# A change to a kernel

A Trainium2 kernel in Tile. Each change is traced through the code before it is run; then its result is given, and at the end why.

## The inputs

From the reference program:

~~~python
D_MODEL = 1024
BATCH = 1
SEQ = 1024
DEPTH = 1
CTX_LEN = 256
GRID_W = 64
W_LRU = 1024
LRU_HEADS = 16
LRU_HEAD_DIM = W_LRU // LRU_HEADS
CONV_W = 4
LRU_C = 8.0
W_FFT = 512
FFT_GROUPS = 4
FFT_GROUP_DIM = W_FFT // FFT_GROUPS
W_POOL = 512
POOL_WINDOWS = (2, 4, 8, 16)
POOL_GROUPS = len(POOL_WINDOWS)
POOL_GROUP_DIM = W_POOL // POOL_GROUPS
N_BRANCH = 3
IN_COLS = 2 * W_LRU + 2 * W_FFT + 2 * W_POOL + N_BRANCH * D_MODEL
SPLIT_POINTS = tuple(int(v) for v in np.cumsum([W_LRU, W_LRU, W_FFT, W_FFT, W_POOL, W_POOL]))
RMS_EPS = 1e-6
POS_BASE = 10000.0
kernel_name = "hybrid_rglru_fourier_pool_dit"
_first_inputs = setup_inputs
_narrow_inputs = setup_inputs
~~~

The reference program's inputs, by name, type and shape:

~~~text
x: float32 [1, 1024, 1024]
c: float32 [1, 1024]
ctx: float32 [1, 256, 1024]
c_ctx: float32 [1024]
norm_g: float32 [1, 1024]
ada_w: float32 [1, 1024, 3072]
ada_b: float32 [1, 3072]
w_in: float32 [1, 1024, 7168]
conv_w: float32 [1, 4, 1024]
conv_b: float32 [1, 1024]
lru_wa: float32 [1, 2, 16, 64, 64]
lru_ba: float32 [1, 2, 1024]
lru_wx: float32 [1, 2, 16, 64, 64]
lru_bx: float32 [1, 2, 1024]
lru_lam: float32 [1, 2, 1024]
fft_w: float32 [1, 4, 128, 128]
pool_w: float32 [1, 4, 128, 128]
pool_scale: float32 [1, 512]
proj_a: float32 [1, 1024, 1024]
proj_b: float32 [1, 512, 1024]
proj_c: float32 [1, 512, 1024]
w_out: float32 [1, 1024, 1024]
final_g: float32 [1024]
~~~

## The kernel

This version passes the check below. Parts that the changes do not touch are left out, as marked.

~~~python
from contextlib import ExitStack
import concourse.bass as bass
import concourse.tile as tile
from concourse import mybir
from concourse._compat import with_exitstack
F32 = mybir.dt.float32
F32R = mybir.dt.float32r
AF = mybir.ActivationFunctionType
ALU = mybir.AluOpType
D = 1024
T = 1024
TC = 256
NK = 8
HALF = 512
EPS = 1e-6
WINS = (2, 4, 8, 16)
O_NG, O_AB, O_CW, O_CB, O_BA, O_BX, O_LAM, O_PS = 0, 8, 32, 64, 72, 88, 104, 120
N_SMALL = 124
B_ULRU, B_ZLRU, B_UF, B_ZF, B_UP, B_ZP, B_G = 0, 8, 16, 20, 24, 28, 32
@with_exitstack
def tile_hybrid_mixer(
    ctx: ExitStack,
    tc: tile.TileContext,
    xT: bass.AP,
    cT: bass.AP,
    cc: bass.AP,
    ada: bass.AP,
    w_in: bass.AP,
    bdw: bass.AP,
# ... lines 30 to 45 left out
):
    nc = tc.nc
    V, S, G, PE, SP = nc.vector, nc.scalar, nc.gpsimd, nc.tensor, nc.sync
    const = ctx.enter_context(tc.tile_pool(name="const", bufs=1))
    p4 = ctx.enter_context(tc.tile_pool(name="p4", bufs=37))
    p5 = ctx.enter_context(tc.tile_pool(name="p5", bufs=9))
    p2 = ctx.enter_context(tc.tile_pool(name="p2", bufs=4))
    p1 = ctx.enter_context(tc.tile_pool(name="p1", bufs=2))
    pacc = ctx.enter_context(tc.tile_pool(name="pacc", bufs=3, space=bass.MemoryType.PSUM))
    psm = ctx.enter_context(tc.tile_pool(name="psm", bufs=2, space=bass.MemoryType.PSUM))
    def f4(name, shape=(128, 1024)):
        return p4.tile(list(shape), F32, tag="t4", name=name)
    def f5(name, n=1280):
        return p5.tile([128, n], F32, tag="t5", name=name)
    def f2(name, shape=(128, 512)):
        return p2.tile(list(shape), F32, tag="t2", name=name)
    def r4(name, shape=(128, 1024)):
        return p4.tile(list(shape), F32R, tag="t4", name=name)
    def r5(name, n=1280):
        return p5.tile([128, n], F32R, tag="t5", name=name)
    def r2(name, shape=(128, 512)):
        return p2.tile(list(shape), F32R, tag="t2", name=name)
    def acc(name):
        return pacc.tile([128, 1024], F32, tag="acc", name=name)
    def sm(name):
        return psm.tile([128, 512], F32, tag="sm", name=name)
    def f(t):
        return t.bitcast(F32)
    def act(o, i, func=AF.Identity, **kw):
        S.activation(out=o, in_=i, func=func, **kw)
    def tt(o, a, b, op):
        V.tensor_tensor(o, a, b, op=op)
    def stt(o, a, s, b, op0, op1, **kw):
        V.scalar_tensor_tensor(o, a, s, b, op0=op0, op1=op1, **kw)
    def dump(name, ap):
        if dbg is not None and name in dbg:
            SP.dma_start(out=dbg[name], in_=ap)
    def split(hi, lo, src, eng="act", low="dve"):
        if eng == "act":
            S.copy(hi, src)
        elif eng == "pool":
            G.tensor_scalar(hi, src, 1.0, 0.0, op0=ALU.mult, op1=ALU.add)
        else:
            V.tensor_copy(hi, src)
        (G if low == "pool" else V).tensor_tensor(lo, src, f(hi), op=ALU.subtract)
    class Weight:
        def __init__(self, name, src, shape=(128, NK, 128), two=False):
            self.name, self.shape, self.two = name, shape, two
            self.raw = (f2 if two else f4)(name + "_f", shape)
            SP.dma_start(out=self.raw, in_=src)
        def mk(self):
            mk = r2 if self.two else r4
            self.hi, self.lo = mk(self.name + "_h", self.shape), mk(self.name + "_l", self.shape)
            return self.hi
        def low(self):
            tt(self.lo, self.raw, f(self.hi), ALU.subtract)
            self.raw = None
        def ready(self, eng="act", low="dve"):
            if self.raw is not None:
                self.mk()
                split(self.hi, self.lo, self.raw, eng, low)
                self.raw = None
            return self
    class Queue:
        AHEAD = 2
        def __init__(self, items):
            self.items, self.made, self.pos = items, [], 0
        def load(self, n):
            while len(self.made) < min(n, len(self.items)):
                key, src, shape, two = self.items[len(self.made)]
                self.made.append((key, Weight(key, src, shape, two)))
        def start(self):
            self.load(self.AHEAD)
        def get(self, key):
            for k, w in self.made:
                if k == key:
                    return w
            raise KeyError(key)
        def take(self, key, eng="act", ahead=1):
            assert self.items[self.pos][0] == key, (key, self.items[self.pos][0])
            self.load(self.pos + 1 + max(self.AHEAD, ahead))
            w = self.made[self.pos][1].ready(eng)
            for n in range(ahead):
                if self.pos + 1 + n < len(self.made):
                    self.made[self.pos + 1 + n][1].ready(eng)
            self.made[self.pos] = (key, None)
            self.pos += 1
            return w
    def mm3(o, pairs, first=True, last=True):
        n = len(pairs)
        for i, (wh, wl, xh, xl) in enumerate(pairs):
            PE.matmul(out=o, lhsT=wl, rhs=xh, start=first and i == 0, stop=False)
            PE.matmul(out=o, lhsT=wh, rhs=xl, start=False, stop=False)
            PE.matmul(out=o, lhsT=wh, rhs=xh, start=False, stop=last and i == n - 1)
    sml = const.tile([128, N_SMALL], F32, name="sml")
    pos = const.tile([128, 320], F32, name="pos")
    ones = const.tile([128, 128], F32, name="ones")
    edge = const.tile([128, 26], F32, name="edge")
    eps = const.tile([128, 1], F32, name="eps")
    sc = const.tile([128, 160], F32, name="sc")
    b1 = sc[:, 0:8]
    gsc = [sc[:, 8:16], sc[:, 16:24]]
    shc = [sc[:, 24:32], sc[:, 32:40]]
    gtc = sc[:, 40:48]
    c8 = sc[:, 48:64]
    c4 = sc[:, 64:80]
    tmp = [sc[:, 80 + 16 * i:96 + 16 * i] for i in range(4)]
    rss = sc[:, 144:160]
    hh = [None] * NK
    hl = [None] * NK
    ch = [None] * 2
    cl = [None] * 2
    def hs(k, h):
        sl = slice(h * HALF, (h + 1) * HALF)
        return hh[k][:, sl], hl[k][:, sl]
    def proj_half(o, w, h, ks=range(NK), **kw):
        mm3(o[:, h * HALF:(h + 1) * HALF],
            [(w.hi[:, k, :], w.lo[:, k, :]) + hs(k, h) for k in ks], **kw)
    def in_block(b):
        return w_in[b]
    KK = (128, NK, 128)
    def item(key):
# ... lines 168 to 170 left out
                return key, in_block(b + int(key[-1])), KK, False
        n = int(key[-1])
        if key[:-1] == "bd":
            return key, bdw[n], (128, 4, 128), True
        if key[:-1] == "pa":
            return key, pa[n], KK, False
        if key[:-1] == "pb":
            return key, pb[n], (128, 4, 128), True
        return key, pc[n], KK, False
    seq = ("u1 z2 z3 z4 bd0 g0 bd1 u2 z5 bd2 u3 z6 bd3 u4 z7 bd4 u5 g1 bd5 u6 g2 bd6 u7 g3 bd7 g4 "
           "g5 pa0 pa1 g6 pa2 g7 pa3 pa4 pa5 pa6 pa7 "
           "UF0 UF1 ZF0 UF2 ZF1 UF3 ZF2 UP3 ZF3 UP2 UP1 UP0 ZP3 ZP2 ZP1 ZP0 "
           "h0 pb0 h1 pb1 h2 pb2 h3 pb3 h4 pb4 h5 pb5 h6 pb6 h7 pb7 i0 i1 i2 i3 i4 i5 i6 i7 "
           "pc0 pc1 pc2 pc3").split()
    queue = Queue([item(k) for k in seq])
    with tc.manual_schedule():
        later = []
        def flush():
            todo = later[:]
            later.clear()
            for t in todo:
                t()
        V.memset(eps, EPS)
        warm = p2.tile([128, 512], F32, tag="t2", name="warm")
        G.memset(warm, 0.5)
        G.memset(ones, 1.0)
        act(rss[:, 0:1], eps, AF.Exp)
        SP.dma_start(out=sml, in_=small)
        SP.dma_start(out=pos, in_=k_pos)
        xt = [f4(f"x{k}") for k in range(NK)]
        ada_t = {}
        def load_ada(k):
            for n in (8 + k, k):
                ada_t[n] = f5(f"ada{n}", 1024) if n in (14, 15) else f4(f"ada{n}")
                SP.dma_start(out=ada_t[n], in_=ada[n])
        sb = [f5("sb0", 1024), f5("sb1", 1024)]
        wt = {}
        for k in range(NK):
            SP.dma_start(out=xt[k], in_=xT[k])
        SP.dma_start(out=sb[0], in_=cc[0:1, :].to_broadcast([128, 1024]))
        load_ada(0)
        wt["u0"] = Weight("wu0", in_block(B_ULRU))
        load_ada(1)
        wt["z0"] = Weight("wz0", in_block(B_ZLRU))
        load_ada(2)
        wt["z1"] = Weight("wz1", in_block(B_ZLRU + 1))
        load_ada(3)
        SP.dma_start(out=sb[1], in_=cc[1:2, :].to_broadcast([128, 1024]))
        load_ada(4)
        cx = []
        def add_pos(k, h0=0, h1=2):
            n = HALF // 64
            v = xt[k][:, h0 * HALF:h1 * HALF].rearrange("p (r c) -> p r c", c=64)
            m = (h1 - h0) * n
            if k < 4:
                e = pos[:, k * 16 + h0 * n:k * 16 + h1 * n].unsqueeze(2).to_broadcast([128, m, 64])
            else:
                e = pos[:, 64 + (k - 4) * 64:64 + (k - 3) * 64].unsqueeze(1).to_broadcast([128, m, 64])
            V.tensor_tensor(v, v, e, op=ALU.add)
        rstd = f5("rstd", 1024)
        junk = f5("junk", 1024)
        junkg = [f5("junkg0", 1024), f5("junkg1", 1024)]
        pre_ps = acc("warm")
        H = [slice(0, HALF), slice(HALF, T)]
        FULL = slice(0, T)
        def warm_up(n):
            for _ in range(n):
                PE.matmul(out=pre_ps[:, 0:512], lhsT=warm[:, 0:128], rhs=warm, start=True, stop=True)
        def rstd_part(vs, pss):
            for v, ps in zip(vs, pss):
                act(v, ps, AF.Ln, scale=1.0 / D, bias=eps)
            for v in vs:
                act(v, v, AF.Exp, scale=-0.5)
        def dot_v(t, v, dst):
            stt(junk, t, 1.0, sb[v], ALU.mult, ALU.mult, accum_out=dst)
        def dot_g(t, v, dst):
            G.tensor_tensor(junkg[0], t, sb[v], op=ALU.mult)
            j = junkg[0]
            later.append(lambda: act(j, j, accum_out=dst))
            junkg.reverse()
        def fix(k, v):
            stt(gsc[v][:, k:k + 1], gsc[v][:, k:k + 1], b1[:, k:k + 1], sml[:, O_NG + k:O_NG + k + 1],
                ALU.add, ALU.mult)
            tt(shc[v][:, k:k + 1], shc[v][:, k:k + 1], sml[:, O_AB + k:O_AB + k + 1], ALU.add)
        def mod(k):
            dot_v(ada_t[8 + k], 0, gsc[0][:, k:k + 1])
            dot_v(ada_t[k], 0, shc[0][:, k:k + 1])
            fix(k, 0)
        def xr(k, sl, eng):
            eng.tensor_tensor(xt[k][:, sl], xt[k][:, sl], rstd[:, sl], op=ALU.mult)
        def h_hi(k, sl):
            v = xt[k][:, sl]
            act(hh[k][:, sl], v, bias=shc[0][:, k:k + 1], scale=gsc[0][:, k:k + 1])
            act(v, v, bias=shc[0][:, k:k + 1], scale=gsc[0][:, k:k + 1])
        def h_lo(k, sl):
            tt(hl[k][:, sl], xt[k][:, sl], f(hh[k])[:, sl], ALU.subtract)
        def wave(k, names):
            for n in range(3):
                for nm in names:
                    w, o = wt[nm], pacc_t[nm]
                    for h in range(2):
                        PE.matmul(out=o[:, H[h]], lhsT=(w.lo if n == 1 else w.hi)[:, k, :], rhs=hs(k, h)[n // 2],
                                  start=k == 0 and n == 0, stop=k == NK - 1 and n == 2)
        def new_h(k):
            hh[k], hl[k] = r4(f"hh{k}"), r4(f"hl{k}")
        def ctx_dot(m, eng):
            k, is_sh = m // 2, m % 2
            eng(ada_t.pop(k if is_sh else 8 + k), 1, (shc if is_sh else gsc)[1][:, k:k + 1])
        lam = sml[:, O_LAM:O_LAM + 16]
        t0, t1, t2, t3 = tmp
        def decay():
            V.tensor_scalar(t0, lam, -1.0, 0.0, op0=ALU.mult, op1=ALU.add)
            tt(t1, t0, lam, ALU.min)
            act(t1, t1, AF.Exp)
            V.tensor_scalar(t0, t0, 0.0, 0.0, op0=ALU.max, op1=ALU.add)
            V.tensor_scalar(t2, t1, 2.0, 0.0, op0=ALU.add, op1=ALU.add)
            V.reciprocal(t2, t2)
            tt(t1, t1, t2, ALU.mult)
            tt(t2, t1, t1, ALU.mult)
            V.tensor_scalar(t3, t2, 1.0 / 15, 0.0, op0=ALU.mult, op1=ALU.add)
            for n in (13, 11, 9, 7, 5, 3):
                stt(t3, t3, 1.0 / n, t2, ALU.add, ALU.mult)
            stt(t3, t3, 1.0, t1, ALU.add, ALU.mult)
            stt(t0, t3, 2.0, t0, ALU.mult, ALU.add)
            V.tensor_scalar(c8, t0, -8.0, 0.0, op0=ALU.mult, op1=ALU.add)
            V.tensor_scalar(c4, t0, 4.0, 0.0, op0=ALU.mult, op1=ALU.add)
        decay()
        V.tensor_scalar(b1, sml[:, O_AB + 8:O_AB + 16], 1.0, 0.0, op0=ALU.add, op1=ALU.add)
        act(rss[:, 0:1], eps, AF.Silu)
        ps = [sm("ss0"), sm("ss1")]
        warm_up(9)
        sq = {}
        def sum_sq(k, h):
            PE.matmul(out=ps[h], lhsT=ones, rhs=sq[k][:, H[h]], start=k == 0, stop=k == NK - 1)
        for k in range(NK):
            sq[k] = f4(f"sq{k}")
            if k == NK - 1:
                for h in range(2):
                    add_pos(k, h, h + 1)
                    act(sq[k][:, H[h]], xt[k][:, H[h]], AF.Square)
                    sum_sq(k, h)
                break
            add_pos(k)
            act(sq[k], xt[k], AF.Square)
            if k in (3, 5):
                G.tensor_tensor(sq[k], sq[k], sq[k - 1], op=ALU.add)
            for n in {0: (0,), 1: (1,), 6: (3, 6, 5)}.get(k, ()):
                for h in range(2):
                    sum_sq(n, h)
        act(sb[0], sb[0], AF.Silu)
        act(rss[:, 0:1], eps, AF.Ln)
        mod(0)
        V.tensor_copy(wt["u0"].mk(), wt["u0"].raw)
        wt["u0"].low()
        mod(1)
        rstd_part([rstd[:, H[0]], rstd[:, H[1]]], ps)
        warm_up(5)
        new_h(0)
        wt["z0"].ready("pool", "pool")
        for h in range(2):
            xr(0, H[h], V)
            h_hi(0, H[h])
        xr(1, FULL, V)
        xr(2, FULL, G)
        wt["z1"].ready("pool", "pool")
        for k in range(3, NK):
            xr(k, FULL, G)
        for h in range(2):
            h_lo(0, H[h])
        pacc_t = {"u0": acc("u0"), "z0": acc("z0"), "z1": acc("z1")}
        wave(0, ("u0", "z0"))
        new_h(1)
        h_hi(1, FULL)
        mod(2)
        h_lo(1, FULL)
        wave(1, ("u0", "z0"))
        wave(0, ("z1",))
        wave(1, ("z1",))
        act(sb[1], sb[1], AF.Silu)
        load_ada(5)
        dots = list(range(16))
        for k in range(2, NK):
            if k + 4 < NK:
                load_ada(k + 4)
            if k == 4:
                for i in range(2):
                    cx.append(f4(f"cx{i}", (128, 4, TC)))
                    SP.dma_start(out=cx[i], in_=cT[i])
            if k == 5:
                queue.start()
            if k == 7:
                queue.get("u1").ready()
            new_h(k)
            h_hi(k, FULL)
            if k < NK - 1:
                mod(k + 1)
            h_lo(k, FULL)
            if k >= 4:
                flush()
                ctx_dot(dots.pop(0), dot_g)
                if k % 2:
                    ctx_dot(dots.pop(0), dot_v)
            if k < NK - 1:
                wave(k, ("u0", "z0", "z1"))
            else:
                for nm in ("z0", "z1", "u0"):
                    wave(k, (nm,))
        for nm in ("z0", "z1"):
            wt.pop(nm)
        def ctx_norm():
            psc = sm("ssc")
            for i in range(2):
                sq = junk if i == 0 else junkg[0]
                act(sq, cx[i].rearrange("p k t -> p (k t)"), AF.Square)
                for k in range(4):
                    PE.matmul(out=psc[:, 0:TC], lhsT=ones, rhs=sq[:, k * TC:(k + 1) * TC],
                              start=i == 0 and k == 0, stop=i == 1 and k == 3)
            rc = rstd[:, 0:TC]
            rstd_part([rc], [psc[:, 0:TC]])
            for k in range(NK):
                fix(k, 1)
            for i in range(2):
                ch[i], cl[i] = r4(f"ch{i}", (128, 4, TC)), r4(f"cl{i}", (128, 4, TC))
                for k in range(4):
                    kk = 4 * i + k
                    v = cx[i][:, k, :]
                    stt(v, v, gsc[1][:, kk:kk + 1], rc, ALU.mult, ALU.mult)
                    act(ch[i][:, k, :], v, bias=shc[1][:, kk:kk + 1])
                    stt(cl[i][:, k, :], v, shc[1][:, kk:kk + 1], f(ch[i])[:, k, :], ALU.add, ALU.subtract)
        A = {}
        def U(j, eng="pool"):
            w = wt[f"u{j}"] = queue.take(f"u{j}", eng, ahead=2)
            pacc_t[f"u{j}"] = acc(f"u{j}")
            for h in range(2):
                proj_half(pacc_t[f"u{j}"], w, h)
        def C(j):
            w = wt.pop(f"u{j}")
            o = pacc_t[f"c{j}"] = sm(f"c{j}")
            mm3(o[:, 0:TC], [(w.hi[:, k, :], w.lo[:, k, :], ch[k // 4][:, k % 4, :], cl[k // 4][:, k % 4, :])
                             for k in range(NK)])
        def Z(j, eng="pool"):
            w = queue.take(f"z{j}", eng)
            pacc_t[f"z{j}"] = acc(f"z{j}")
            for h in range(2):
                proj_half(pacc_t[f"z{j}"], w, h)
        def ZA(j):
            A["sz", j] = f4(f"sz{j}")
            act(A["sz", j], pacc_t.pop(f"z{j}"), AF.Silu)
        def conv(j, o, ps, n):
            cw = lambda i: sml[:, O_CW + i * 8 + j:O_CW + i * 8 + j + 1]
            act(o, ps[:, 0:n], bias=sml[:, O_CB + j:O_CB + j + 1], scale=cw(2))
            stt(o[:, 2:n], ps[:, 0:n - 2], cw(0), o[:, 2:n], ALU.mult, ALU.add)
            stt(o[:, 1:n], ps[:, 0:n - 1], cw(1), o[:, 1:n], ALU.mult, ALU.add)
            stt(o[:, 0:n - 1], ps[:, 1:n], cw(3), o[:, 0:n - 1], ALU.mult, ALU.add)
        def CVL(j):
            xc = A["xc", j] = f5(f"xc{j}")
            conv(j, xc[:, TC:], pacc_t.pop(f"u{j}"), T)
        def CVC(j):
            xc = A["xc", j]
            conv(j, xc[:, 0:TC], pacc_t.pop(f"c{j}"), TC)
            xh, xl = A["xh", j], A["xl", j] = r5(f"xh{j}"), r5(f"xl{j}")
            split(xh, xl, xc, "dve")
        def CV(j):
            CVL(j)
            CVC(j)
        def BD(j):
            w = queue.take(f"bd{j}", "pool", ahead=2 if j == 7 else 1)
            xh, xl = A.pop(("xh", j)), A.pop(("xl", j))
            small_ps = None
            for m, (dr, kind) in enumerate(((0, "r"), (0, "i"), (1, "r"), (1, "i"))):
                o = acc(f"bd{j}_{m}")
                if m % 2 == 0:
                    small_ps = sm(f"bdc{j}_{m}")
                oc = small_ps[:, (m % 2) * TC:(m % 2 + 1) * TC]
                for lo, hi, dst in ((TC, TC + HALF, o[:, 0:HALF]), (TC + HALF, TC + T, o[:, HALF:T]), (0, TC, oc)):
                    mm3(dst, [(w.hi[:, m, :], w.lo[:, m, :], xh[:, lo:hi], xl[:, lo:hi])])
                g = A[kind, j, dr] = f5(f"{kind}{j}_{dr}")
                bcol = (O_BA if kind == "r" else O_BX) + dr * 8 + j
                bias = sml[:, bcol:bcol + 1]
                lat = g[:, TC:] if dr == 0 else g[:, 0:T]
                cxt = g[:, 0:TC] if dr == 0 else g[:, T:]
                act(lat, o, AF.Sigmoid, bias=bias)
                act(cxt, oc, AF.Sigmoid, bias=bias)
        def IX(j):
            xc = A.pop(("xc", j))
            i0, i1 = A["i", j, 0], A["i", j, 1]
            G.tensor_tensor(i0, i0, xc, op=ALU.mult)
            G.tensor_tensor(i1[:, 0:T], i1[:, 0:T], xc[:, TC:], op=ALU.mult)
            G.tensor_tensor(i1[:, T:], i1[:, T:], xc[:, 0:TC], op=ALU.mult)
        def EXP(j):
            for dr in range(2):
                a = A["a", j, dr] = f5(f"a{j}_{dr}")
                r = A["r", j, dr]
                act(a, r, AF.Exp, scale=c8[:, dr * 8 + j:dr * 8 + j + 1])
                act(r, r, AF.Tanh, scale=c4[:, dr * 8 + j:dr * 8 + j + 1])
        def SQ(j):
            for dr in range(2):
                r = A["r", j, dr]
                act(r, r, AF.Sqrt)
        def BB(j, dr):
            a, r, i = A["a", j, dr], A["r", j, dr], A["i", j, dr]
            stt(r, a, 1.0, r, ALU.add, ALU.mult)
            tt(r, r, i, ALU.mult)
        def SCAN(j, dr):
            a, b, o = A.pop(("a", j, dr)), A.pop(("r", j, dr)), A["i", j, dr]
            if dr:
                a, b, o = a[:, ::-1], b[:, ::-1], o[:, ::-1]
            V.tensor_tensor_scan(o, a, b, 0.0, op0=ALU.mult, op1=ALU.add)
        def Y(j):
            y = A["y", j] = f4(f"y{j}")
            tt(y, A.pop(("i", j, 0))[:, TC:], A.pop(("i", j, 1))[:, 0:T], ALU.add)
            tt(y, y, A.pop(("sz", j)), ALU.mult)
        gate = {}
        def gate_evac(b, d):
            def e(o):
                gate[b, d] = f5(f"g{b}_{d}", 1024) if b == 0 and d >= 5 else f4(f"g{b}_{d}")
                act(gate[b, d], o, AF.Sigmoid)
            return e
        def P(key, evac, eng="act"):
            w = queue.take(key, eng)
            o = acc(key)
            for h in range(2):
                proj_half(o, w, h)
            flush()
            evac(o)
        ZA(0)
        U(1, "act")
        ZA(1)
        for _ in range(3):
            ctx_dot(dots.pop(), dot_v)
        CVL(0)
        Z(2, "act")
        flush()
        while dots:
            if len(dots) % 3 == 2:
                ctx_dot(dots.pop(0), dot_g)
            else:
                ctx_dot(dots.pop(), dot_v)
        flush()
        ctx_norm()
        ZA(2)
        Z(3)
        CVL(1)
        ZA(3)
        C(0)
        C(1)
        CVC(0)
        Z(4)
        CVC(1)
        BD(0)
        EXP(0)
        IX(0)
        SQ(0)
        P("g0", gate_evac(0, 0), "pool")
        BB(0, 0)
        BB(0, 1)
        SCAN(0, 0)
        SCAN(0, 1)
        Y(0)
        BD(1)
        for j in range(2, 8):
            EXP(j - 1)
            IX(j - 1)
            SQ(j - 1)
            U(j)
            BB(j - 1, 0)
            SCAN(j - 1, 0)
            C(j)
            CV(j)
            if j < 6:
                ZA(j + 2)
            BB(j - 1, 1)
            SCAN(j - 1, 1)
            if j < 5:
                Z(j + 3)
            else:
                P(f"g{j - 4}", gate_evac(0, j - 4), "pool")
            Y(j - 1)
            BD(j)
        yh, yl = [None] * 8, [None] * 8
        def ysplit(j):
            yl[j] = r4(f"yl{j}")
            yh[j] = r4(f"yh{j}") if j < 2 else r5(f"yh{j}", 1024)
            split(yh[j], yl[j], A.pop(("y", j)))
        EXP(7)
        IX(7)
        ysplit(0)
        SQ(7)
        ysplit(1)
        P("g4", gate_evac(0, 4))
        BB(7, 0)
        SCAN(7, 0)
        BB(7, 1)
        later.extend([lambda: ysplit(2), lambda: ysplit(3)])
        P("g5", gate_evac(0, 5))
        SCAN(7, 1)
        Y(7)
        for j in range(4, 8):
            ysplit(j)
        dump("y", f(yl[0]))
        def PA(d):
            w = queue.take(f"pa{d}")
            o = acc(f"pa{d}")
            for h in range(2):
                sl = slice(h * HALF, (h + 1) * HALF)
                mm3(o[:, sl], [(w.hi[:, k, :], w.lo[:, k, :], yh[k][:, sl], yl[k][:, sl]) for k in range(NK)])
            g = gate[0, d]
            tt(g, g, o, ALU.mult)
        def mod_gate(k):
            t = f5(f"adg{k}", 1024)
            SP.dma_start(out=t, in_=ada[16 + k])
            return t
        for key in "pa0 pa1 g6 pa2 g7 pa3 pa4 pa5 pa6 pa7".split():
            if key[0] == "g":
                P(key, gate_evac(0, int(key[1])))
            else:
                PA(int(key[2]))
        macc = [gate.pop((0, d)) for d in range(8)]
        dump("m0", macc[0])
        tabs = {}
        TW = (774, 1024, 512)
        def load_tabs():
            off = 0
            for n, wd in enumerate(TW):
                lo = f4(f"tf{n}", (128, wd))
                SP.dma_start(out=lo, in_=k_tab[:, off:off + wd])
                tabs[n] = lo
                off += wd
        def split_tabs():
            for n, wd in enumerate(TW):
                raw = tabs[n]
                tabs[n] = (r5(f"th{n}", wd), r5(f"tl{n}", wd))
                split(*tabs[n], raw)
        def table(cls, b):
            if cls == 0:
                n, sl = 0, slice(b * 258, (b + 1) * 258)
            elif cls < 3:
                n, sl = 1, slice((cls - 1) * 512 + b * 256, (cls - 1) * 512 + (b + 1) * 256)
            else:
                n, sl = 2, slice(b * 256, (b + 1) * 256)
            return tabs[n][0][:, sl], tabs[n][1][:, sl]
        pq = {}
        def group_dft():
            cg = f4("cg", (128, 256))
            SP.dma_start(out=cg, in_=k_mat[:, 256:512])
            fw = f4("fw", (128, 512))
            SP.dma_start(out=fw, in_=gw[:, 0, :, :].rearrange("p g o -> p (g o)"))
            pq["h"], pq["l"] = [], []
            for n in range(2):
                ps = sm(f"pq{n}")
                PE.matmul(out=ps, lhsT=cg[:, n * 128:(n + 1) * 128], rhs=fw, start=True, stop=True)
                hi, lo = r2(f"pqh{n}"), r2(f"pql{n}")
                split(hi, lo, ps)
                pq["h"].append(hi)
                pq["l"].append(lo)
        ff = {}
        def u_evac(g):
            def e(o):
                u = f4(f"uf{g}")
                S.copy(u, o)
                ue, uo = f4(f"ue{g}"), f4(f"uo{g}")
                tt(ue[:, 1:512], u[:, 1:512], u[:, 1023:512:-1], ALU.add)
                V.tensor_copy(ue[:, 0:513:512], u[:, 0:513:512])
                tt(uo[:, 1:512], u[:, 1:512], u[:, 1023:512:-1], ALU.subtract)
                w = f4(f"fo{g}")
                tt(w[:, 0:256], ue[:, 0:256], ue[:, 512:256:-1], ALU.add)
                tt(w[:, 256:512], ue[:, 0:256], ue[:, 512:256:-1], ALU.subtract)
                tt(w[:, 513:768], uo[:, 1:256], uo[:, 511:256:-1], ALU.subtract)
                V.memset(w[:, 512:513], 0.0)
                tt(w[:, 769:1024], uo[:, 1:256], uo[:, 511:256:-1], ALU.add)
                V.tensor_copy(w[:, 768:769], uo[:, 256:257])
                fh, fl = r4(f"fh{g}"), r4(f"fl{g}")
                ex = p1.tile([128, 2, 128], F32R, tag="t1", name=f"ex{g}")
                xf = p1.tile([128, 128], F32, tag="t1b", name=f"xf{g}")
                V.memset(xf, 0.0)
                V.tensor_copy(xf[:, 0:1], ue[:, 256:257])
                split(ex[:, 0, :], ex[:, 1, :], xf, "dve")
                split(fh, fl, w)
                ff["f", g] = (fh, fl, ex)
            return e
        def S1(g):
            fh, fl, ex = ff.pop(("f", g))
            o, o2 = acc(f"s1_{g}"), sm(f"s1e_{g}")
            for b in range(8):
                n = b // 4
# ... lines 656 to 658 left out
            mm3(o2[:, 0:128], [(ex[:, 0, :], ex[:, 1, :], pq["h"][0][:, g * 128:(g + 1) * 128],
                                pq["l"][0][:, g * 128:(g + 1) * 128])])
            ah, al = r4(f"ah{g}"), r4(f"al{g}")
            split(ah, al, o)
            xe = p1.tile([128, 2, 128], F32R, tag="t1", name=f"xe{g}")
# ... lines 664 to 666 left out
        def S2(g):
            ah, al, xe = ff.pop(("a", g))
            o, o2 = acc(f"s2_{g}"), sm(f"s2e_{g}")
            for cls, dst in ((0, o2[:, 0:258]), (1, o[:, 512:768]), (2, o[:, 0:256]), (3, o[:, 256:512])):
                prs = []
# ... lines 672 to 676 left out
                mm3(dst, prs)
            c = f4(f"cs{g}")
            S.copy(c[:, 0:513:2], o2[:, 0:257])
            S.copy(c[:, 1:512:2], o[:, 512:768])
            sv = o[:, 0:512].rearrange("p (e k) -> p k e", e=2)
            y = yb[g] = f4(f"yb{g}")
            tt(y[:, 0:512].rearrange("p (k e) -> p k e", e=2), c[:, 0:512].rearrange("p (k e) -> p k e", e=2), sv,
               ALU.subtract)
            cv = c[:, 0:512].rearrange("p (k e) -> p k e", e=2)
            tt(cv, cv, sv, ALU.add)
            z = A.pop(("szf", g))
            tt(y[:, 0:512], y[:, 0:512], z[:, 0:512], ALU.mult)
            tt(y[:, 512:1024], c[:, 512:0:-1], z[:, 512:1024], ALU.mult)
        def z_evac(nm, g):
            def e(o):
                A[nm, g] = f4(f"{nm}{g}")
                act(A[nm, g], o, AF.Silu)
            return e
        pw = {}
        def load_poolw():
            raw = f4("pwf", (128, 512))
            SP.dma_start(out=raw, in_=gw[:, 1, :, :].rearrange("p g o -> p (g o)"))
            pw["h"], pw["l"] = r4("pwh", (128, 512)), r4("pwl", (128, 512))
            split(pw["h"], pw["l"], raw)
        def pool_evac(g):
            def e(o):
                w = WINS[g]
                hw = w // 2
                new = f4 if g == 3 else lambda nm: f5(nm, 1024)
                u = new(f"up{g}")
                S.copy(u, o)
                sf = p1.tile([128, 16], F32, tag="t1", name=f"sf{g}")
                if hw > 1:
                    V.tensor_tensor_scan(sf[:, 0:w][:, ::-1], ones[:, 0:w], u[:, T - w:T][:, ::-1], 0.0,
                                         op0=ALU.mult, op1=ALU.add)
                cur = u
# ... lines 713 to 719 left out
                def tail():
                    q = new(f"pp{g}")
                    eo = hw - 1
                    tt(q[:, 0:hw], cur[:, hw - 1:w - 1], edge[:, eo:eo + hw], ALU.mult)
                    tt(q[:, 0:hw], q[:, 0:hw], u[:, 0:hw], ALU.subtract)
                    stt(q[:, hw:T - hw + 1], cur[:, w - 1:T], 1.0 / w, u[:, hw:T - hw + 1], ALU.mult, ALU.subtract)
                    if hw > 1:
                        ro = 15 + sum(x // 2 - 1 for x in WINS[:g])
                        tt(q[:, T - hw + 1:T], sf[:, 1:hw], edge[:, ro:ro + hw - 1], ALU.mult)
                        tt(q[:, T - hw + 1:T], q[:, T - hw + 1:T], u[:, T - hw + 1:T], ALU.subtract)
                    ff["p", g] = (r4(f"ph{g}"), r4(f"pl{g}"))
                    split(*ff["p", g], q)
# ... lines 732 to 734 left out
        def MP(g):
            ph, pl = ff.pop(("p", g))
            o = acc(f"mp{g}")
            sl = slice(g * 128, (g + 1) * 128)
            for h in range(2):
                hs_ = slice(h * HALF, (h + 1) * HALF)
                mm3(o[:, hs_], [(pw["h"][:, sl], pw["l"][:, sl], ph[:, hs_], pl[:, hs_])])
            yc[g] = A.pop(("szp", g))
            y = yc[g]
            stt(y, o, sml[:, O_PS + g:O_PS + g + 1], y, ALU.mult, ALU.mult)
# ... lines 745 to 747 left out
        for key in ("UF0 UF1 s10 ZF0 s20 UF2 s11 ZF1 s21 UF3 s12 ZF2 s22 UP3 s13 ZF3 s23 UP2 UP1 UP0 ZP3 mp3 "
                    "ZP2 mp2 ZP1 mp1 ZP0 mp0").split():
# ... lines 750 to 761 left out
        def bsplit(ys):
            r = []
            for g in range(4):
                h, l = r5(f"bh{g}", 1024), r4(f"bl{g}")
                split(h, l, ys[g])
                ys[g] = None
                r.append((h, l))
            return r
        def PB(w, ys, o, g0=0):
            for h in range(2):
                sl = slice(h * HALF, (h + 1) * HALF)
                mm3(o[:, sl], [(w.hi[:, g0 + g, :], w.lo[:, g0 + g, :], ys[g][0][:, sl],
                                ys[g][1][:, sl]) for g in range(4)])
        sbg = f5("sbg", 1024)
        SP.dma_start(out=sbg, in_=cc[0:1, :].to_broadcast([128, 1024]))
        ident = p1.tile([128, 128], F32, tag="t1", name="ident")
# ... lines 778 to 796 left out
        for h in range(2):
            ps = sm(f"gt{h}")
            for i in range(4):
                d = 4 * h + i
                dg = p1.tile([128, 128], F32, tag="t1b", name=f"dg{d}")
# ... lines 802 to 805 left out
        def load_wo(k):
            wol[k] = f4(f"wof{k}")
            SP.dma_start(out=wol[k], in_=wo[k])
        def prep_wo(k):
            raw = wol[k]
            woh[k], wol[k] = r4(f"woh{k}"), r4(f"wol{k}")
            split(woh[k], wol[k], raw)
        mh, ml = [None] * 8, [None] * 8
        def msplit(d):
            m = macc[d]
            macc[d] = None
            mh[d], ml[d] = r4(f"mh{d}"), r4(f"ml{d}")
            split(mh[d], ml[d], m)
        def scale_wo(k):
            G.tensor_tensor(wol[k], wol[k], gtb, op=ALU.mult)
# ... lines 821 to 844 left out
        def load_res(i):
            xp[i] = f5(f"xr{i}", 1024)
            er = f2(f"er{i}")
            SP.dma_start(out=xp[i], in_=xn[i * 128:(i + 1) * 128, :])
            for r in range(2):
                SP.dma_start(out=er[r * 64:(r + 1) * 64, :],
                             in_=k_row[2 * i + r:2 * i + r + 1, :].to_broadcast([64, 512]))
            G.tensor_tensor(xp[i][:, 0:512], xp[i][:, 0:512], er, op=ALU.add)
            G.tensor_tensor(xp[i][:, 512:1024], xp[i][:, 512:1024], colt, op=ALU.add)
# ... lines 854 to 856 left out
        def WO(i, ks, first, last):
            if first:
                po[i] = acc(f"o{i}")
            for h in range(2):
                sl = slice(h * HALF, (h + 1) * HALF)
                mm3(po[i][:, sl], [(mh[k][:, i * 128:(i + 1) * 128], ml[k][:, i * 128:(i + 1) * 128],
                                    woh[k][:, sl], wol[k][:, sl]) for k in ks], first=first, last=last)
# ... lines 864 to 893 left out
    def emb(n):
        ang = np.arange(n, dtype=f32)[:, None] * omega[None, :]
        return np.concatenate([np.sin(ang), np.cos(ang)], axis=-1).astype(f32)
# ... lines 897 to 924 left out
    x, cx = a["x"][0], a["ctx"][0]
# ... lines 926 to 951 left out
_NAMES = ["xT", "cT", "cc", "ada", "w_in", "bdw", "gw", "pa", "pb", "pc", "wo", "small", "fg", "xn", "k_pos", "k_mat",
          "k_tab", "k_edge", "k_row", "k_col"]
def kernel(**inputs):
# ... lines 955 to 958 left out
    for name, a in zip(_NAMES, _layout(inputs)):
        arrays[f"in_{name}"] = a
        args.append(nc.dram_tensor(f"in_{name}", a.shape, mybir.dt.from_np(a.dtype), kind="ExternalInput").ap())
    args.append(nc.dram_tensor("out", (T, D), F32, kind="ExternalOutput").ap())
# ... lines 963 to 967 left out
~~~

## The check

Each version is built for the chip and then run in the instruction-level simulator with its race detector on. The run must end, and the outputs must be finite and agree with the reference within bounds. A version can fail by a data race, a semaphore race, a deadlock, NaN or inf, wrong values, a read of memory that it has not written, or a refusal by the build. The simulator fills memory that was never written with NaN and refuses most reads of bytes that still belong to an earlier tile. Tile gives a tile its slot at its first write; tiles of one tag take their slots in the order in which the code first writes them, while other ready work may be reordered; a deadlock over slots is found when the kernel is built.

## Change 1, to the kernel above

~~~diff
--- before.py
+++ after.py
@@ -97,8 +97,8 @@
             mk = r2 if self.two else r4
             self.hi, self.lo = mk(self.name + "_h", self.shape), mk(self.name + "_l", self.shape)
             return self.hi
-        def low(self):
-            tt(self.lo, self.raw, f(self.hi), ALU.subtract)
+        def low(self, eng):
+            eng.tensor_tensor(self.lo, self.raw, f(self.hi), op=ALU.subtract)
             self.raw = None
         def ready(self, eng="act", low="dve"):
             if self.raw is not None:
@@ -121,13 +121,13 @@
                 if k == key:
                     return w
             raise KeyError(key)
-        def take(self, key, eng="act", ahead=1):
+        def take(self, key, eng="act", ahead=1, low="dve"):
             assert self.items[self.pos][0] == key, (key, self.items[self.pos][0])
             self.load(self.pos + 1 + max(self.AHEAD, ahead))
-            w = self.made[self.pos][1].ready(eng)
+            w = self.made[self.pos][1].ready(eng, low)
             for n in range(ahead):
                 if self.pos + 1 + n < len(self.made):
-                    self.made[self.pos + 1 + n][1].ready(eng)
+                    self.made[self.pos + 1 + n][1].ready(eng, low)
             self.made[self.pos] = (key, None)
             self.pos += 1
             return w
@@ -177,7 +177,7 @@
         if key[:-1] == "pb":
             return key, pb[n], (128, 4, 128), True
         return key, pc[n], KK, False
-    seq = ("u1 z2 z3 z4 bd0 g0 bd1 u2 z5 bd2 u3 z6 bd3 u4 z7 bd4 u5 g1 bd5 u6 g2 bd6 u7 g3 bd7 g4 "
+    seq = ("u1 z2 z3 bd0 z4 g0 bd1 u2 z5 bd2 u3 z6 bd3 u4 z7 bd4 u5 g1 bd5 u6 g2 bd6 u7 g3 bd7 g4 "
            "g5 pa0 pa1 g6 pa2 g7 pa3 pa4 pa5 pa6 pa7 "
            "UF0 UF1 ZF0 UF2 ZF1 UF3 ZF2 UP3 ZF3 UP2 UP1 UP0 ZP3 ZP2 ZP1 ZP0 "
            "h0 pb0 h1 pb1 h2 pb2 h3 pb3 h4 pb4 h5 pb5 h6 pb6 h7 pb7 i0 i1 i2 i3 i4 i5 i6 i7 "
@@ -201,7 +201,7 @@
         ada_t = {}
         def load_ada(k):
             for n in (8 + k, k):
-                ada_t[n] = f5(f"ada{n}", 1024) if n in (14, 15) else f4(f"ada{n}")
+                ada_t[n] = f5(f"ada{n}", 1024) if n in (12, 13, 14, 15) else f4(f"ada{n}")
                 SP.dma_start(out=ada_t[n], in_=ada[n])
         sb = [f5("sb0", 1024), f5("sb1", 1024)]
         wt = {}
@@ -228,7 +228,7 @@
                 e = pos[:, 64 + (k - 4) * 64:64 + (k - 3) * 64].unsqueeze(1).to_broadcast([128, m, 64])
             V.tensor_tensor(v, v, e, op=ALU.add)
         rstd = f5("rstd", 1024)
-        junk = f5("junk", 1024)
+        junk = p2.tile([128, 1024], mybir.dt.bfloat16, tag="t2", name="junk")
         junkg = [f5("junkg0", 1024), f5("junkg1", 1024)]
         pre_ps = acc("warm")
         H = [slice(0, HALF), slice(HALF, T)]
@@ -258,12 +258,12 @@
             fix(k, 0)
         def xr(k, sl, eng):
             eng.tensor_tensor(xt[k][:, sl], xt[k][:, sl], rstd[:, sl], op=ALU.mult)
-        def h_hi(k, sl):
-            v = xt[k][:, sl]
-            act(hh[k][:, sl], v, bias=shc[0][:, k:k + 1], scale=gsc[0][:, k:k + 1])
-            act(v, v, bias=shc[0][:, k:k + 1], scale=gsc[0][:, k:k + 1])
-        def h_lo(k, sl):
-            tt(hl[k][:, sl], xt[k][:, sl], f(hh[k])[:, sl], ALU.subtract)
+        def h_hi(k, sls):
+            for o in (hh, xt):
+                for sl in sls:
+                    act(o[k][:, sl], xt[k][:, sl], bias=shc[0][:, k:k + 1], scale=gsc[0][:, k:k + 1])
+        def h_lo(k, sl, eng):
+            eng.tensor_tensor(hl[k][:, sl], xt[k][:, sl], f(hh[k])[:, sl], op=ALU.subtract)
         def wave(k, names):
             for n in range(3):
                 for nm in names:
@@ -298,7 +298,7 @@
         V.tensor_scalar(b1, sml[:, O_AB + 8:O_AB + 16], 1.0, 0.0, op0=ALU.add, op1=ALU.add)
         act(rss[:, 0:1], eps, AF.Silu)
         ps = [sm("ss0"), sm("ss1")]
-        warm_up(9)
+        warm_up(6)
         sq = {}
         def sum_sq(k, h):
             PE.matmul(out=ps[h], lhsT=ones, rhs=sq[k][:, H[h]], start=k == 0, stop=k == NK - 1)
@@ -312,37 +312,39 @@
                 break
             add_pos(k)
             act(sq[k], xt[k], AF.Square)
-            if k in (3, 5):
+            if k == 5:
                 G.tensor_tensor(sq[k], sq[k], sq[k - 1], op=ALU.add)
-            for n in {0: (0,), 1: (1,), 6: (3, 6, 5)}.get(k, ()):
+            for n in {0: (0,), 1: (1,), 2: (2,), 3: (3,), 6: (6, 5)}.get(k, ()):
                 for h in range(2):
                     sum_sq(n, h)
         act(sb[0], sb[0], AF.Silu)
         act(rss[:, 0:1], eps, AF.Ln)
         mod(0)
         V.tensor_copy(wt["u0"].mk(), wt["u0"].raw)
-        wt["u0"].low()
-        mod(1)
+        wt["u0"].low(G)
+        dot_v(ada_t[9], 0, gsc[0][:, 1:2])
         rstd_part([rstd[:, H[0]], rstd[:, H[1]]], ps)
         warm_up(5)
         new_h(0)
         wt["z0"].ready("pool", "pool")
         for h in range(2):
             xr(0, H[h], V)
-            h_hi(0, H[h])
+        h_hi(0, H)
+        dot_v(ada_t[1], 0, shc[0][:, 1:2])
+        fix(1, 0)
         xr(1, FULL, V)
         xr(2, FULL, G)
         wt["z1"].ready("pool", "pool")
         for k in range(3, NK):
             xr(k, FULL, G)
         for h in range(2):
-            h_lo(0, H[h])
+            h_lo(0, H[h], V)
         pacc_t = {"u0": acc("u0"), "z0": acc("z0"), "z1": acc("z1")}
         wave(0, ("u0", "z0"))
         new_h(1)
-        h_hi(1, FULL)
+        h_hi(1, (FULL,))
         mod(2)
-        h_lo(1, FULL)
+        h_lo(1, FULL, V)
         wave(1, ("u0", "z0"))
         wave(0, ("z1",))
         wave(1, ("z1",))
@@ -356,19 +358,22 @@
                 for i in range(2):
                     cx.append(f4(f"cx{i}", (128, 4, TC)))
                     SP.dma_start(out=cx[i], in_=cT[i])
-            if k == 5:
-                queue.start()
-            if k == 7:
-                queue.get("u1").ready()
             new_h(k)
-            h_hi(k, FULL)
+            h_hi(k, (FULL,))
             if k < NK - 1:
                 mod(k + 1)
-            h_lo(k, FULL)
-            if k >= 4:
+            h_lo(k, FULL, G if k == 6 else V)
+            if k in (4, 5):
                 flush()
                 ctx_dot(dots.pop(0), dot_g)
-                if k % 2:
+            if k == 6:
+                for _ in range(2):
+                    ctx_dot(dots.pop(0), dot_v)
+                queue.start()
+                queue.get("u1").ready("pool", "pool")
+            if k == 7:
+                flush()
+                for _ in range(4):
                     ctx_dot(dots.pop(0), dot_v)
             if k < NK - 1:
                 wave(k, ("u0", "z0", "z1"))
@@ -377,29 +382,28 @@
                     wave(k, (nm,))
         for nm in ("z0", "z1"):
             wt.pop(nm)
-        def ctx_norm():
-            psc = sm("ssc")
+        psc = sm("ssc")
+        rc = rstd[:, 0:TC]
+        sq = junkg[0]
+        def ctx_square():
             for i in range(2):
-                sq = junk if i == 0 else junkg[0]
-                act(sq, cx[i].rearrange("p k t -> p (k t)"), AF.Square)
-                for k in range(4):
-                    PE.matmul(out=psc[:, 0:TC], lhsT=ones, rhs=sq[:, k * TC:(k + 1) * TC],
-                              start=i == 0 and k == 0, stop=i == 1 and k == 3)
-            rc = rstd[:, 0:TC]
-            rstd_part([rc], [psc[:, 0:TC]])
-            for k in range(NK):
-                fix(k, 1)
-            for i in range(2):
-                ch[i], cl[i] = r4(f"ch{i}", (128, 4, TC)), r4(f"cl{i}", (128, 4, TC))
-                for k in range(4):
-                    kk = 4 * i + k
-                    v = cx[i][:, k, :]
-                    stt(v, v, gsc[1][:, kk:kk + 1], rc, ALU.mult, ALU.mult)
-                    act(ch[i][:, k, :], v, bias=shc[1][:, kk:kk + 1])
-                    stt(cl[i][:, k, :], v, shc[1][:, kk:kk + 1], f(ch[i])[:, k, :], ALU.add, ALU.subtract)
+                act(junkg[i], cx[i].rearrange("p k t -> p (k t)"), AF.Square)
+            G.tensor_tensor(sq, sq, junkg[1], op=ALU.add)
+            for n in (2 * TC, TC):
+                G.tensor_tensor(sq[:, 0:n], sq[:, 0:n], sq[:, n:2 * n], op=ALU.add)
+        def ctx_sum():
+            PE.matmul(out=psc[:, 0:TC], lhsT=ones, rhs=sq[:, 0:TC], start=True, stop=True)
+        def ctx_scale(k):
+            fix(k, 1)
+            v = cx[k // 4][:, k % 4, :]
+            stt(v, v, gsc[1][:, k:k + 1], rc, ALU.mult, ALU.mult)
+            act(ch[k // 4][:, k % 4, :], v, bias=shc[1][:, k:k + 1])
+        def ctx_low(k):
+            v = cx[k // 4][:, k % 4, :]
+            stt(cl[k // 4][:, k % 4, :], v, shc[1][:, k:k + 1], f(ch[k // 4])[:, k % 4, :], ALU.add, ALU.subtract)
         A = {}
-        def U(j, eng="pool"):
-            w = wt[f"u{j}"] = queue.take(f"u{j}", eng, ahead=2)
+        def U(j, eng="pool", low="dve"):
+            w = wt[f"u{j}"] = queue.take(f"u{j}", eng, 2, low)
             pacc_t[f"u{j}"] = acc(f"u{j}")
             for h in range(2):
                 proj_half(pacc_t[f"u{j}"], w, h)
@@ -416,18 +420,26 @@
         def ZA(j):
             A["sz", j] = f4(f"sz{j}")
             act(A["sz", j], pacc_t.pop(f"z{j}"), AF.Silu)
-        def conv(j, o, ps, n):
+        def conv_center(j, o, ps, n):
+            act(o, ps[:, 0:n], bias=sml[:, O_CB + j:O_CB + j + 1], scale=sml[:, O_CW + 16 + j:O_CW + 17 + j])
+        def conv_taps(j, o, ps, n):
             cw = lambda i: sml[:, O_CW + i * 8 + j:O_CW + i * 8 + j + 1]
-            act(o, ps[:, 0:n], bias=sml[:, O_CB + j:O_CB + j + 1], scale=cw(2))
             stt(o[:, 2:n], ps[:, 0:n - 2], cw(0), o[:, 2:n], ALU.mult, ALU.add)
             stt(o[:, 1:n], ps[:, 0:n - 1], cw(1), o[:, 1:n], ALU.mult, ALU.add)
             stt(o[:, 0:n - 1], ps[:, 1:n], cw(3), o[:, 0:n - 1], ALU.mult, ALU.add)
+        def CVL0(j):
+            A["xc", j] = f5(f"xc{j}")
+            conv_center(j, A["xc", j][:, TC:], pacc_t[f"u{j}"], T)
+        def CVL1(j):
+            conv_taps(j, A["xc", j][:, TC:], pacc_t.pop(f"u{j}"), T)
         def CVL(j):
-            xc = A["xc", j] = f5(f"xc{j}")
-            conv(j, xc[:, TC:], pacc_t.pop(f"u{j}"), T)
+            CVL0(j)
+            CVL1(j)
         def CVC(j):
             xc = A["xc", j]
-            conv(j, xc[:, 0:TC], pacc_t.pop(f"c{j}"), TC)
+            ps = pacc_t.pop(f"c{j}")
+            conv_center(j, xc[:, 0:TC], ps, TC)
+            conv_taps(j, xc[:, 0:TC], ps, TC)
             xh, xl = A["xh", j], A["xl", j] = r5(f"xh{j}"), r5(f"xl{j}")
             split(xh, xl, xc, "dve")
         def CV(j):
@@ -486,46 +498,50 @@
                 gate[b, d] = f5(f"g{b}_{d}", 1024) if b == 0 and d >= 5 else f4(f"g{b}_{d}")
                 act(gate[b, d], o, AF.Sigmoid)
             return e
-        def P(key, evac, eng="act"):
-            w = queue.take(key, eng)
+        def P(key, evac, eng="act", low="dve"):
+            w = queue.take(key, eng, 1, low)
             o = acc(key)
             for h in range(2):
                 proj_half(o, w, h)
             flush()
             evac(o)
+        ctx_square()
         ZA(0)
-        U(1, "act")
+        U(1, "pool", "pool")
+        ctx_sum()
         ZA(1)
-        for _ in range(3):
-            ctx_dot(dots.pop(), dot_v)
-        CVL(0)
-        Z(2, "act")
-        flush()
+        rstd_part([rc], [psc[:, 0:TC]])
+        CVL0(0)
+        ch[:] = [r4(f"ch{i}", (128, 4, TC)) for i in range(2)]
+        cl[:] = [r4(f"cl{i}", (128, 4, TC)) for i in range(2)]
         while dots:
-            if len(dots) % 3 == 2:
-                ctx_dot(dots.pop(0), dot_g)
-            else:
-                ctx_dot(dots.pop(), dot_v)
-        flush()
-        ctx_norm()
-        ZA(2)
-        Z(3)
-        CVL(1)
-        ZA(3)
+            ctx_dot(dots.pop(0), dot_v)
+        for k in range(NK):
+            ctx_scale(k)
+            if k:
+                ctx_low(k - 1)
+        ctx_low(NK - 1)
+        Z(2)
+        CVL1(0)
         C(0)
         C(1)
+        ZA(2)
         CVC(0)
-        Z(4)
+        CVL(1)
         CVC(1)
+        Z(3)
+        act(rss[:, 0:1], eps, AF.Sigmoid)
         BD(0)
         EXP(0)
         IX(0)
         SQ(0)
-        P("g0", gate_evac(0, 0), "pool")
+        ZA(3)
+        Z(4)
         BB(0, 0)
+        SCAN(0, 0)
         BB(0, 1)
-        SCAN(0, 0)
         SCAN(0, 1)
+        P("g0", gate_evac(0, 0), "pool", "pool")
         Y(0)
         BD(1)
         for j in range(2, 8):
~~~

### Trace

1. The hunks in order.
 - `low(self, eng)`: the engine of the lo subtraction becomes an argument.
 - `take(..., low)`: passes the lo engine through.
 - `seq`: `bd0` moves ahead of `z4`.
 - `load_ada`: ada12 and ada13 move from tag t4 to t5.
 - `junk`: from t5 F32 to t2 bf16 [128,1024].
 - `h_hi`, `h_lo`: a slice list and an engine argument.
 - `warm_up(6)`; the square sums regrouped; `mod(1)` split in two.
 - The k loop: context dots and `queue.start()` moved.
 - `ctx_norm` becomes `ctx_square`, `ctx_sum`, `ctx_scale`, `ctx_low`.
 - `conv` is split into centre and taps, `CVL` into `CVL0` and `CVL1`.
 - `P` and `U` gain `low`; the stretch from `ZA(0)` to `BD(1)` is reordered.

2. `low`. The one printed call is `wt["u0"].low(G)`. Operands are raw (F32, SBUF), `f(hi)` and lo, so GpSimd touches no PSUM. `ready` does its own `split` and never calls `low`. The Pool order is u0 low, the z0 split, `xr(2)`, the z1 split, `xr(3)` and on. u0 low waits only for the VectorE copy, and the `xr` calls wait for rstd from ScalarE, which needs nothing later on Pool. No cycle.

3. Does `seq` match the takes? The takes are U(1), Z(2), Z(3), BD(0), Z(4), g0, BD(1), then U(2), Z(5), BD(2). The list is `u1 z2 z3 bd0 z4 g0 bd1 u2 z5 bd2`, so the assert holds. Loads: `start` makes u1, z2; U(1) loads to 3 (z3); Z(2) to 4 (bd0); Z(3) to 5 (z4); BD(0) to 6 (g0); Z(4) to 7 (bd1); P g0 to 8 (u2). Every weight readied one or two ahead is already loaded.

4. Tag t2, four slots of 2048 bytes. junk is 1024 × 2 = 2048 bytes, so the slot does not grow. First writes: warm, junk, bd0_f (in Z(2)), bd0_h, bd0_l (in Z(3)). The fifth tile needs warm's slot; warm's last reader is `warm_up(5)`, long before. bd1_f comes in Z(4): bd0_f is freed by its split, and junk's last writer is the `while dots` loop before Z(2). No wait points forward.

5. Is junk legal as bf16? `stt(junk, t, 1.0, sb[v], ..., accum_out=dst)` writes SBUF from two SBUF inputs; dst is a column of F32 `sc`. The Trainium skill gives VectorE an fp32 internal datapath; it does not say that the accumulator takes the rounded output. Even if it did, rounding 1024 products to bf16 independently leaves a small error in the sum. junk's old reader, `sq = junk if i == 0`, is removed, so nothing reads it. A builder refusal over a bf16 output beside an fp32 accumulator is not shown, and remains a residual risk.

6. Tag t5, nine slots. First writes: sb0, sb1, ada12, rstd, ada13, ada14, ada15, junkg0 (k=4), junkg1 (k=5). That is nine without reuse. The tenth is xc0 in `CVL0(0)`. junkg1 is last read by the Pool add in `ctx_square`, junkg0 by `ctx_sum`; both precede `CVL0(0)` and neither waits on it. Then xh0, xl0, xc1, xh1, xl1 come after the dots, which free ada12 to ada15 and sb1; rstd goes after `ctx_scale`.

7. BD(0) on t5: six live, then r, i, r make nine; i0_1 takes a slot after the last bd0 matmul reads xh0. EXP(0): a0_0 fills the ninth, a0_1 needs xc0, freed by IX(0) on Pool. Is Pool held up? Before IX(0) it has only the z4 hi split from `take("bd0", "pool")`, needing z4_f and a t4 slot. IX needs the i tiles, which ScalarE writes before EXP. It resolves.

8. Tag t4, 37 slots. After the first DMAs: 8 x, ada8–11, ada0–4, three raw weights = 20. sq0–7 make 28, u0 hi and lo 30. After the squares and raw weights go and h0, h1 exist: 25. ada5, ada6, h2 (net one): 28; ada7 and h3: 30; two cx and h4, less ada8: 32; k=5: 32. k=6: peak 34, then 31 after two dots, 35 with u1_f, z2_f, u1 hi and lo, 34 without u1_f. k=7: peak 36, then down to 31 after four dots. It fits 37. After the waves it is 27; sz0, z2, z3, sz1 bring 32; the last dots free ada4–7 before ch and cl take four. No forward wait.

9. PSUM. acc has three: warm is free before z1. U(1) takes z0's slot after ZA(0), Z(2) takes z1's after ZA(1); u0, u1, z2 are then live. CVL1(0), ZA(2), CVL(1) free them before Z(3). z3 stays through BD(0), which cycles two slots, each freed by its sigmoids; ZA(3) follows SQ(0). z4 likewise stays through BD(1) and U(2) until ZA(4). sm: ssc after ss0, ss1; c0, c1 after; both are released by CVC before BD(1)'s and BD(0)'s bdc tiles are needed.

10. Square sums: sq4 is folded into sq5; summed are 0, 1, 2, 3, 6, 5 and last 7. Start is at 0, stop at 7; all eight are counted. Context: junkg0 + junkg1 gives 1024 columns, `n` = 512 then 256 folds four blocks into 256. One F32 matmul with start and stop sums partitions. Rebinding `sq` comes after every printed call of `sum_sq`; junkg is not reversed again, since `dot_g` runs only at k=4 and 5.

11. Is every `later` item run before junkg is overwritten? k=4's runs at the k=5 flush, k=5's at the k=7 flush; `ctx_square` follows. Dots: 0, 1, then 2–3, then 4–7, then 8–15 in the loop: sixteen. `fix(k, 1)` runs once per k, after them.

12. `h_hi`: all hh slices are written from xt before xt is overwritten in place, so hh takes the unmodulated value. `dot_v(ada_t[1]...)` and `fix(1, 0)` precede `h_hi(1, ...)`. `h_lo` on G for k=6 has SBUF operands only.

13. `conv_center` scale is column O_CW+16+j, equal to `cw(2)`. CVL0 reads `pacc_t` without pop, CVL1 pops it. VectorE runs dots, `ctx_scale` and `ctx_low(k-1)` alternately with ScalarE; cl(k-1) follows ch(k-1), and neither waits on a later instruction. The extra `act(rss[:, 0:1], eps, AF.Sigmoid)` writes a scratch column that no printed line reads.

14. Weighing: slot counts, orders and sums close. The riskiest new access is junk in t2, closed by the `while dots` loop ending before bd1_f; its bf16 output beside an fp32 accumulator is the remaining doubt. The forecast is a pass.

Verdict before the run: it passes the check (chance of passing: 83 in 100).

### Result

The version passed the check.

## Why change 1 passed

A near version deadlocked:

~~~text
DeadlockException: Deadlock detected!
Tile hl4_386 (needed by I-393, InstTensorTensor from kernel.py::266) is waiting for a slot of tag 't4' of pool 'p4' (bufs=37); all of that tag's slots are held by ada0_112, ada10_122, ada11_128, ada12_133, ada13_311, ada1_118, ada2_124, ada3_130, ada4_135, ada5_313, ada6_317, ada7_348, ada8_110, ada9_116, cx0_377, cx1_379, hh0_237, hh1_277, hh2_319, hh3_350, hh4_385, hl0_238, hl1_278, hl2_320, hl3_351, u1_f_381, wu0_h_220, wu0_l_221, wz0_h_239, wz0_l_240, wz1_h_251, wz1_l_252, x4_95, x5_96, x6_97, x7_98, z2_f_383.
If the tiles on a line above must be live at the same time, raise bufs= for their tag or give some of them another tag.
[cut]
~~~

From that version to this one (the hunks that bear on the fault; 11 others are left out):

~~~diff
--- before.py
+++ after.py
@@ -202,5 +202,5 @@
         def load_ada(k):
             for n in (8 + k, k):
-                ada_t[n] = f5(f"ada{n}", 1024) if n in (14, 15) else f4(f"ada{n}")
+                ada_t[n] = f5(f"ada{n}", 1024) if n in (12, 13, 14, 15) else f4(f"ada{n}")
                 SP.dma_start(out=ada_t[n], in_=ada[n])
         sb = [f5("sb0", 1024), f5("sb1", 1024)]
@@ -229,5 +229,5 @@
             V.tensor_tensor(v, v, e, op=ALU.add)
         rstd = f5("rstd", 1024)
-        junk = f5("junk", 1024)
+        junk = p2.tile([128, 1024], mybir.dt.bfloat16, tag="t2", name="junk")
         junkg = [f5("junkg0", 1024), f5("junkg1", 1024)]
         pre_ps = acc("warm")
@@ -357,14 +359,20 @@
                     cx.append(f4(f"cx{i}", (128, 4, TC)))
                     SP.dma_start(out=cx[i], in_=cT[i])
-                queue.start()
             new_h(k)
-            h_hi(k, FULL)
+            h_hi(k, (FULL,))
             if k < NK - 1:
                 mod(k + 1)
-            h_lo(k, FULL, V if k < 6 else G)
-            if k == 5:
+            h_lo(k, FULL, G if k == 6 else V)
+            if k in (4, 5):
+                flush()
+                ctx_dot(dots.pop(0), dot_g)
+            if k == 6:
+                for _ in range(2):
+                    ctx_dot(dots.pop(0), dot_v)
+                queue.start()
                 queue.get("u1").ready("pool", "pool")
             if k == 7:
-                for _ in range(6):
+                flush()
+                for _ in range(4):
                     ctx_dot(dots.pop(0), dot_v)
             if k < NK - 1:
~~~

The place that decides is tag t4 with `bufs=37`. By count the k loop peaks at 34 slots when hl4 is first written and at 36 when hl7 is, so it fits.

The near version asked for a 38th. Its message lists 37 holders while hl4 waits. Among them are ada12 and ada13, then still in t4, and u1_f and z2_f, loaded by `queue.start()` at k == 4. Its first `ctx_dot` came at k == 7, so ada8 and ada0 were held too, as they still are in this version when hl4 is written. The hh and hl tiles stay held past the waves, since the later projections read them, and x4 is released by the very `h_lo` that waits. Nothing could let go.

Here `n in (12, 13, 14, 15)` puts ada12 and ada13 in t5, and `queue.start()` waits until k == 6, after four dots have freed ada8, ada0, ada9 and ada1. The message's 37 less ada12, ada13, u1_f and z2_f gives 33, and hl4 makes 34. Moving junk to t2 makes t5's room: sb0, sb1, ada12 to ada15, rstd and the two junkg are exactly nine.

The later start alone would not do: with ada12 and ada13 left in t4, the peak at hl7 would be 38 (not run). The rule, that first writes take slots in code order, comes from the check's text.

The trace in hindsight. The forecast was right. Step 8 decided it: its 32 at the end of k=4, with x4 and ada8 added back, is the 34 at hl4, which agrees with the message's list less ada12, ada13, u1_f and z2_f, plus hl4; its 36 at k=7 and 27 after the waves also recount. Step 6's nine t5 tiles and step 4's t2 order recount too.

Step 14 does name junk in t2 as the riskiest access, while the margins are thinner in step 6, where t5 is full at nine of nine, and in step 8, 36 of 37 slots in the tag that deadlocked in the near version.

The pass settles step 5's doubt for this build: the bf16 output beside an F32 accumulator was accepted and the values stayed in bounds. What the chip accumulates remains not run. No step leaned on left-out lines.

To carry over. When a change moves prefetches or the reads that free tiles, count the live tiles of each shared tag at every loop trip, before the trip's own releases. Count also the tag that receives any tile moved to make room.
